# A change to a kernel

A Trainium2 kernel in raw Bass. Each change is traced through the code before it is run; then its result is given, and at the end why.

## The inputs

From the reference program:

~~~python
D_MODEL = 1024
BATCH = 1
SEQ = 1024
DEPTH = 1
DEC_BATCH = 8
DEC_SEQ = 16
PAST_LEN = 512
CHUNK = 64
RMS_EPS = 1e-6
L2_EPS = 1e-6
A_HEADS = 8
A_HEAD_DIM = 64
A_WIDTH = A_HEADS * A_HEAD_DIM
A_PREV_CHUNKS = 8
A_REACH = A_PREV_CHUNKS * CHUNK
A_BAND = A_REACH + CHUNK
MAX_REL = 128
B_HEADS = 4
B_DK = 128
B_DV = 128
B_KW = B_HEADS * B_DK
B_VW = B_HEADS * B_DV
B_CONV_CH = 2 * B_KW + B_VW
CONV_WIDTH = 4
D_FF = 4 * D_MODEL
IN_SPLIT_SIZES = (A_WIDTH, A_WIDTH, A_WIDTH, B_CONV_CH, B_VW, B_HEADS, B_HEADS, D_MODEL, D_MODEL)
IN_COLS = sum(IN_SPLIT_SIZES)
kernel_name = "hybrid_chunkband_attn_gated_deltanet_step"
_drawn_inputs = setup_inputs
def setup_inputs(seed: int = 0) -> dict:
    key = jax.random.key(seed)
    ks = jax.random.split(key, 24)
    f32 = jnp.float32
    cache_len = min(A_REACH, PAST_LEN)
    def nrm(k, shape, scale):
        return jax.random.normal(k, shape, f32) * scale
    def gain(k, shape):
        return 1.0 + 0.02 * jax.random.normal(k, shape, f32)
    return {
        'x_prompt': nrm(ks[0], (BATCH, SEQ, D_MODEL), 1.0),
        'x_sample': nrm(ks[1], (DEC_BATCH, DEC_SEQ, D_MODEL), 1.0),
        'cache_attn_k': nrm(ks[2], (DEPTH, DEC_BATCH, cache_len, A_HEADS, A_HEAD_DIM), 1.0),
        'cache_attn_v': nrm(ks[3], (DEPTH, DEC_BATCH, cache_len, A_HEADS, A_HEAD_DIM), 1.0),
        'state_conv': nrm(ks[4], (DEPTH, DEC_BATCH, CONV_WIDTH - 1, B_CONV_CH), 1.0),
        'state_delta': nrm(ks[5], (DEPTH, DEC_BATCH, B_HEADS, B_DK, B_DV), B_DK ** -0.5),
        'norm_mix_pre': gain(ks[6], (DEPTH, D_MODEL)),
        'w_in': nrm(ks[7], (DEPTH, D_MODEL, IN_COLS), D_MODEL ** -0.5),
        'rel_bias': nrm(ks[8], (DEPTH, A_HEADS, 2 * MAX_REL + 1), 0.2),
        'conv_w': nrm(ks[9], (DEPTH, CONV_WIDTH, B_CONV_CH), CONV_WIDTH ** -0.5),
        'a_log': jnp.log(jax.random.uniform(ks[10], (DEPTH, B_HEADS), f32, 1.0, 16.0)),
        'dt_bias': nrm(ks[11], (DEPTH, B_HEADS), 0.1),
        'delta_norm_w': gain(ks[12], (DEPTH, B_DV)),
        'w_proj_a': nrm(ks[13], (DEPTH, A_WIDTH, D_MODEL), A_WIDTH ** -0.5),
        'w_proj_b': nrm(ks[14], (DEPTH, B_VW, D_MODEL), B_VW ** -0.5),
        'w_out': nrm(ks[15], (DEPTH, D_MODEL, D_MODEL), D_MODEL ** -0.5),
        'norm_mix_post': gain(ks[16], (DEPTH, D_MODEL)),
        'norm_mlp_pre': gain(ks[17], (DEPTH, D_MODEL)),
        'w_up': nrm(ks[18], (DEPTH, D_MODEL, D_FF), D_MODEL ** -0.5),
        'w_down': nrm(ks[19], (DEPTH, D_FF, D_MODEL), D_FF ** -0.5),
        'norm_mlp_post': gain(ks[20], (DEPTH, D_MODEL)),
    }
def setup_inputs(seed=0):
    import zlib
    import numpy as np
    out = dict(_drawn_inputs(seed))
    spreads = {}
    factors = {'dt_bias': 3.915,
     'delta_norm_w': 37.28,
     'norm_mix_post': 10.265,
     'norm_mlp_pre': 37.399,
     'norm_mlp_post': 64.425,
     'rel_bias': 6.114,
     'cache_attn_k': 3.377}
    for name, (base, spread) in spreads.items():
        noise = np.random.default_rng([zlib.crc32(name.encode()), seed]).standard_normal(out[name].shape)
        drawn = base * np.exp(spread * noise) if base else spread * noise
        out[name] = __import__('jax').numpy.asarray(drawn.astype(out[name].dtype))
    for name, factor in factors.items():
        out[name] = (out[name] * factor).astype(out[name].dtype)
    return out
~~~

## The kernel

This version passes the check below. Parts that the changes do not touch are left out, as marked.

~~~python
import math
from contextlib import ExitStack
import concourse.bass as bass
from concourse import mybir
ALU = mybir.AluOpType
ACT = mybir.ActivationFunctionType
AX = mybir.AxisListType
F32 = mybir.dt.float32
F32R = mybir.dt.float32r
P = 128
D = 1024
DC = D // P
# ... lines 13 to 17 left out
TG, NTG = 384, T // 384
# ... lines 19 to 33 left out
LEVELS = (1, 2, 4, 8, 16, 32)
WRING = 2
SLAB = 4 * DC * P
def bc(ap, at, n):
    a = ap.unsqueeze(at)
    shape = list(a.shape)
    shape[at] = n
    return a.to_broadcast(shape)
# ... lines 42 to 50 left out
    env.sems = []
# ... lines 52 to 57 left out
def slab_memory(env, tag, c):
    return [[c.enter_context(env.nc.sbuf_tensor(f"{tag}_{kind}{i}", [P, DC, P], dt)) for i in range(WRING)]
# ... lines 60 to 63 left out
def split_hi(act, w, i, s, last=None):
# ... lines 65 to 82 left out
def stage_norm_in(env):
# ... lines 84 to 89 left out
    with ExitStack() as c:
# ... lines 91 to 124 left out
        def _(sp):
# ... lines 126 to 146 left out
        def _(act):
            act.wait_ge(const, 1)
            for t in range(NT):
# ... lines 150 to 155 left out
                act.activation(root[:, t:t + 1], ss[:, t:t + 1], ACT.Sqrt, bias=env.eps[:, 0:1],
                               scale=1.0 / D).then_inc(rooted, 1)
# ... lines 158 to 163 left out
        def _(dve):
# ... lines 165 to 179 left out
        def _(pool):
# ... lines 181 to 223 left out
        def _(pe):
# ... lines 225 to 239 left out
def stage_in_proj(env):
    nc, I = env.nc, env.inp
    with ExitStack() as c:
# ... lines 243 to 252 left out
        at = env.arena
# ... lines 254 to 273 left out
        def _(sp):
# ... lines 275 to 287 left out
        def _(pool):
# ... lines 289 to 298 left out
        def _(act):
# ... lines 300 to 337 left out
        def _(dve):
# ... lines 339 to 353 left out
            steps = 0
# ... lines 355 to 426 left out
        def _(pe):
# ... lines 428 to 453 left out
def stage_attention(env):
# ... lines 455 to 458 left out
    NU = NPT * STEP
# ... lines 460 to 472 left out
    with ExitStack() as c:
        def sb(name, shape):
            return c.enter_context(nc.sbuf_tensor("a_" + name, shape, F32))
# ... lines 476 to 495 left out
        S = [c.enter_context(nc.psum_tensor(f"a_S{i}", [P, 1024], F32)) for i in range(2)]
# ... lines 497 to 523 left out
        STEPS = NU + 6
# ... lines 525 to 527 left out
        def _(sp):
# ... lines 529 to 533 left out
            def load_k(b):
                if b >= 2:
                    sp.wait_ge(tr_made, job["K", 2 * (b - 2) + 1] + 1)
# ... lines 537 to 570 left out
        def _(pool):
# ... lines 572 to 600 left out
        def _(act):
            for n in range(0, NPRE, 2):
                pre_read(act, n, lambda d, x: act.activation(d, x, ACT.Copy), pre_a)
            def tr_out(j):
# ... lines 605 to 622 left out
                act.activation(dst, src, ACT.Copy).then_inc(tr_read, 1)
# ... lines 624 to 635 left out
        def _(dve):
# ... lines 637 to 651 left out
            def soft(u):
# ... lines 653 to 658 left out
                if prompt(u):
                    b, h, n, _ = keys_of(u)
                    W, near = n * P, min(n * P, 2 * P)
                    if W > near:
                        dve.tensor_scalar(x[:, 0:W - near], ps[:, 0:W - near], SC, bias[:, h, 0:1],
                                          ALU.mult, ALU.add).then_inc(s_biased, 1)
# ... lines 665 to 675 left out
                else:
                    W, b = KEYS, u // STEP
                    if b == 0:
                        dve.wait_ge(sb_in, 16 * AH)
                        dve.tensor_copy(bias_own_d, bc(bias_s[:, P:P + TS], 1, NB)).then_inc(bias_made, 1)
                    dve.tensor_scalar(x[:, 0:3 * P], ps[:, 0:3 * P], SC, bias_s[:, 0:1],
                                      ALU.mult, ALU.add).then_inc(s_biased, 1)
                    dve.scalar_tensor_tensor(out=x[:, 3 * P:4 * P], in0=ps[:, 3 * P:4 * P], scalar=SC,
                                             in1=bias_s[:, 0:P], op0=ALU.mult, op1=ALU.add).then_inc(s_biased, 1)
                    if b == 0:
                        dve.wait_ge(bias_made, 3)
                    dve.scalar_tensor_tensor(out=x[:, 4 * P:5 * P], in0=ps[:, 4 * P:5 * P], scalar=SC,
                                             in1=bias_own_b[:, b, :], op0=ALU.mult, op1=ALU.add).then_inc(s_read, 1)
# ... lines 689 to 694 left out
            def recip(u):
# ... lines 696 to 702 left out
                dve.tensor_scalar(x, x, rinv[:, r:r + 1], None, ALU.mult).then_inc(p_scaled, 1)
# ... lines 704 to 734 left out
        def _(pe):
# ... lines 736 to 769 left out
            def scores_stream(u):
                pe.wait_ge(s_read, u - 1)
                ps, b = S[u % 2], u // STEP
                pe.wait_ge(tr_read, job["K", 2 * b + 1] + 1)
# ... lines 774 to 781 left out
            def turn(j):
# ... lines 783 to 794 left out
                else:
                    b, half = divmod(x, 2)
                    pe.wait_ge(k_landed[b % 2], 16 * (b // 2 + 1))
                    for i in range(8):
                        pair, t = 2 * half + i // 4, i % 4
# ... lines 800 to 839 left out
def stage_delta(env):
    nc, I, O_ = env.nc, env.inp, env.out
    L = 64
    NC = NT * 2
    SAMPLE = 2
    GROUPS = [range(a, min(a + 4, NC)) for a in range(0, NC, 4)]
    NG = len(GROUPS)
    def first_token(n):
        return TP + L * n if n < SAMPLE else L * (n - SAMPLE)
    def levels(n):
        return 4 if n < SAMPLE else len(LEVELS)
    def steps(n):
# ... lines 852 to 887 stand in the diff
        if kind == "grp":
# ... lines 889 to 895 stand in the diff
        if kind == "heads":
            return {"mask": ("pool",), "read": ("pe", "dve", "act", "pool"), "out": ("pe", "dve", "act"),
                    "spread": ("dve",), "write": ("pe", "dve")}[s].count(eng)
        return {"mean": ("dve", "act"), "norm": ("dve",)}.get(s, ("pe", "dve")).count(eng)
    place = {}
    for eng in ("pe", "act", "dve", "pool"):
        for kind in ("grp", "prep", "scan", "heads", "fin"):
            for i, item in enumerate(x for x in SCHED if x[0] == kind and has(eng, x)
                                     and not (eng == "act" and x[2] in ("sums", "out"))):
                place[(eng, *item)] = i + 1
    sem = {}
    for eng, what in (("pe", "products"), ("act", "moved"), ("dve", "combined"), ("pool", "masked")):
        for kind in ("grp", "prep", "scan", "heads", "fin"):
            sem[eng, kind], = sems(env, "d", f"{kind}_{what}")
    def wait(e, eng, *item):
        e.wait_ge(sem[eng, item[0]], place[(eng, *item)])
    def did(eng, ins, item):
        ins.then_inc(sem[eng, item[0]], 1)
# ... lines 914 to 921 left out
    z_in, sq_made, sq_read, gates, gsum, gexp, cleared, dstep, osq, own, sent, mem4_made = sems(
# ... lines 923 to 926 left out
    with ExitStack() as c:
        def sb(name, shape):
            return c.enter_context(nc.sbuf_tensor("d_" + name, shape, F32))
        def at(name, shape, offset):
# ... lines 931 to 940 left out
        KQ = [sb(f"kq{i}", [P, 2, 2, L]) for i in range(4)]
        M = [sb(f"m{i}", [P, len(LEVELS), 2, L]) for i in range(4)]
# ... lines 943 to 945 left out
        kbe = [sb(f"kbe{i}", [P, 2, P]) for i in range(4)]
        U0 = [sb(f"u0{i}", [P, 2, P]) for i in range(4)]
# ... lines 948 to 950 left out
        S, Sd = sb("state", [P, 2, 2, P]), sb("state_decayed", [P, 2, 2, P])
# ... lines 952 to 954 left out
        wm_flat, qm_flat = sb("w_masked", [P, 1024]), sb("q_masked", [P, 1024])
        Wm = wm_flat[:, :].rearrange("p (x a r f t) -> p x a r f t", x=2, a=4, r=2, f=2)
        Qm = qm_flat[:, :].rearrange("p (h c r f t) -> p h c r f t", h=HB, c=2, r=2, f=2)
        spread = wm_flat[:, :].rearrange("p (i r v) -> p i r v", i=2, v=P)
        vec = sb("vec", [P, 10, NC, 2])
        eg, er, kn2, r2, s_, negs, nk, bq, ms, rso = (vec[:, i, :, :] for i in range(10))
# ... lines 961 to 968 left out
        B = [c.enter_context(nc.psum_tensor(f"d_B{i}", [P, 512], F32)) for i in range(8)]
        Z0, Z1, Z2, Z7 = B[4:8]
        block = c.enter_context(nc.Block())
        def slot(n):
            return n % 4
# ... lines 974 to 979 left out
        def pairs(ap):
            return ap.rearrange("p (q m) -> p q m", q=2)
# ... lines 982 to 990 left out
        def solved(n):
            return n + 1 - n % 2
        HEADQ = [(cc, p) for cc in range(2) for p in range(2)]
        @block.sync
        def _(sp):
            def conv(g):
                ts = first_token(GROUPS[g][0])
                w = L * len(GROUPS[g])
                sp.dma_start(C[g % 2][:, :, 0:w], env.proj[3 * AW:3 * AW + CONV, ts:ts + w].rearrange(
                    "(c p) t -> p c t", p=P)).then_inc(c_in[g % 2], 16)
            def gate(g):
                for a in range(0, len(GROUPS[g]), 2):
                    ts = first_token(GROUPS[g][a])
                    sp.dma_start(z[:, :, L * a:L * a + 2 * L], env.proj[COL_Z:COL_Z + 4 * P, ts:ts + 2 * L].rearrange(
                        "(c p) t -> p c t", p=P)).then_inc(z_in, 16)
            conv(1)
            for h in range(HB):
# ... lines 1008 to 1016 stand in the diff
                        if k % 2 == 0:
                            wait(sp, "dve", "heads", 3, "write")
                        sp.dma_start(O_["sample_delta"][0, :, h].rearrange("b k v -> k b v"), sh[h][:, :, :]).then_inc(sent, 16)
                    for raw, sem_, m in ((env.raw[0], ahead0, 0), (env.raw[1], ahead1, 1)):
# ... lines 1021 to 1032 stand in the diff
                sp.dma_start(dst[x], S[:, x, :, :]).then_inc(own, 16)
            sp.wait_ge(ahead1, 32)
            sp.wait_ge(sent, 16 * HB)
# ... lines 1036 to 1044 stand in the diff
                    continue
                if kind == "grp":
                    mine = GROUPS[n]
                    if n:
                        wait(pool, "pe", "grp", n - 1, "decay")
                    parts = ((0, 2, 1), (2, 4, 0)) if n == 0 else ((0, len(mine), 0),)
                    for a, b_, k in parts:
                        out = G[:, a:b_, :, :]
# ... lines 1053 to 1067 stand in the diff
                            wait(pool, "pe", "heads", 0, "out")
                        else:
                            wait(pool, "pe", "scan", n - 8, "out")
                    ins = pool.tensor_tensor(QK[n % 8][:, :, :], KQ[k][:, :, 0, :], bc(env.cumc[:, kind_of(n), :], 1, 2),
                                             ALU.mult)
                elif s == "turn":
                    k = slot(n)
                    wait(pool, "dve", "grp", n // 4, "cols")
                    if n >= 4:
                        wait(pool, "dve", "prep", n - 4, "x0")
                    ins = pool.tensor_tensor(S0[k][:, :, :], bc(env.identc[:, :], 1, 2), bc(s_[:, n, :], 2, L), ALU.mult)
                elif kind == "scan":
                    if n == SAMPLE:
                        pool.wait_ge(cleared, 4)
                        pool.wait_ge(gexp, 3)
                    else:
                        wait(pool, "dve", "scan", n - 1, "write")
                    ins = pool.tensor_tensor(Sd[:, :, :, :], S[:, :, :, :], bc(gl_p[:, n - SAMPLE, :, :], 3, P), ALU.mult)
                elif s == "mask":
                    wait(pool, "act", "prep", 1, "solve")
                    pool.wait_ge(cleared, 4)
# ... lines 1089 to 1106 left out
        def _(act):
# ... lines 1108 to 1110 left out
            act.activation(eg, pr, ACT.Exp).then_inc(gexp, 1)
# ... lines 1112 to 1114 left out
            for item in SCHED:
# ... lines 1116 to 1118 left out
                if kind == "grp":
                    mine = GROUPS[n]
                    w = L * len(mine)
                    if s == "decay":
                        wait(act, "pe", *item)
                        if n >= 2:
                            wait(act, "dve", "prep", GROUPS[n - 2][-1], "pair")
                        ins = act.activation(E[n % 2][:, 0:len(mine), :, :].rearrange("p c q i -> p (c q i)"),
                                             Z7[:, 0:2 * w], ACT.Exp)
                    elif s == "sums":
                        for i in range(2):
# ... lines 1130 to 1135 left out
                            elif n:
                                wait(act, "pe", "grp", n - 1, "sums")
# ... lines 1138 to 1140 left out
                    else:
                        wait(act, "pe", *item)
                        cols = Z7[:, 256:256 + 4 * len(mine)].rearrange("p (c k q) -> p c k q", k=2, q=2)
                        ins = act.activation(nk[:, mine[0]:mine[-1] + 1, :], cols[:, :, 1, :], ACT.Sqrt,
                                             bias=env.eps[:, 0:1])
                elif kind == "prep":
                    k = slot(n)
                    wait(act, "pe", *item)
                    if s == "turn":
                        wait(act, "act", "grp", n // 4, "cols")
                        act.wait_ge(gexp, 3)
# ... lines 1152 to 1161 stand in the diff
                        ins = act.activation(DD[k][:, 1, :, :].rearrange("p q m -> p (q m)"), B[k][:, P:2 * P], ACT.Copy)
                    elif s == "solve":
                        for m in (n - 1, n):
                            if m >= 8:
                                if m - 8 < SAMPLE:
                                    wait(act, "pool", "heads", 0, "mask")
                                    wait(act, "dve", "heads", 0, "read")
                                else:
                                    wait(act, "pe", "scan", m - 8, "read")
                                    wait(act, "dve", "scan", m - 8, "read")
                            ins = act.activation(WU[m % 8][:, :], B[slot(m)][:, :], ACT.Copy)
                    else:
                        ins = act.activation(X[k][:, :, :].rearrange("p q m -> p (q m)"), B[k][:, 0:P], ACT.Copy)
                elif kind == "scan" and s == "read":
                    wait(act, "pe", *item)
                    if n >= SAMPLE + 2:
                        wait(act, "dve", "scan", n - 2, "out")
                    else:
                        wait(act, "dve", "heads", 0, "out")
# ... lines 1181 to 1198 left out
                else:
                    mine = GROUPS[n]
# ... lines 1201 to 1204 left out
                    act.wait_ge(z_in, 16 * sum(len(GROUPS[i]) // 2 for i in range(n + 1)))
                    ins = act.activation(z[:, :, 0:w], z[:, :, 0:w], ACT.Silu)
                    if n == 1:
                        act.wait_ge(ahead0, 32)
                        act.activation(env.hi0[:, :, :], env.raw[0][:, :, :], ACT.Copy).then_inc(ahead_hi, 1)
                did("act", ins, item)
        @block.vector
        def _(dve):
# ... lines 1213 to 1227 left out
            for item in SCHED:
# ... lines 1229 to 1231 left out
                if kind == "grp":
                    mine = GROUPS[n]
                    tiles = slice(mine[0], mine[-1] + 1)
                    w = L * len(mine)
                    if s == "sums":
                        wait(dve, "pe", *item)
                        if n:
                            wait(dve, "pe", "grp", n - 1, "cols")
                        ins = dve.tensor_copy(rows[:, 0:w], Z7[:, 0:w])
                    else:
                        wait(dve, "act", *item)
                        cols = Z7[:, 256:256 + 4 * len(mine)].rearrange("p (c k q) -> p c k q", k=2, q=2)
                        dve.tensor_scalar(bq[:, tiles, :], cols[:, :, 0, :], EPS, 128.0 * EPS, ALU.add, ALU.mult)
                        step(dve.tensor_scalar(kn2[:, tiles, :], cols[:, :, 1, :], EPS, None, ALU.add))
                        step(dve.reciprocal(r2[:, tiles, :], kn2[:, tiles, :]))
                        step(dve.tensor_tensor(s_[:, tiles, :], r2[:, tiles, :], beta[:, tiles, :], ALU.mult))
                        ins = dve.tensor_scalar(negs[:, tiles, :], s_[:, tiles, :], -1.0, None, ALU.mult)
                elif kind == "prep":
                    k = slot(n)
                    wait(dve, "pe", *item)
# ... lines 1252 to 1258 stand in the diff
                        wait(dve, "act", *item)
                        if n >= 8 + SAMPLE:
                            wait(dve, "pe", "scan", n - 8, "write")
                        elif n >= 8:
# ... lines 1263 to 1268 stand in the diff
                        wait(dve, "pool", "prep", n, "turn")
                        if n >= 4:
                            wait(dve, "pe", "prep", n - 4, f"{last_level(n - 4)}a")
                        for p in range(2):
                            ins = dve.scalar_tensor_tensor(out=DD[k][:, 0, p, :], in0=B[k][:, p * L:p * L + L],
                                                           scalar=negs[:, n, p:p + 1], in1=S0[k][:, p, :],
                                                           op0=ALU.mult, op1=ALU.add)
                    else:
                        j = int(s[0])
                        if j == 1:
                            wait(dve, "act", "prep", n, "x0t")
                            wait(dve, "dve", "prep", n, "x0")
                        else:
                            wait(dve, "dve", "prep", n, f"{j - 1}b")
# ... lines 1283 to 1285 left out
                elif kind == "scan":
                    wait(dve, "pe", *item)
                    if s == "read":
                        wait(dve, "act", "prep", solved(n), "solve")
                        if n >= SAMPLE + 2:
                            wait(dve, "pe", "scan", n - 2, "out")
                        else:
                            wait(dve, "pe", "heads", 0, "out")
                            wait(dve, "dve", "heads", 3, "spread")
                        ins = dve.tensor_tensor(vn[:, n % 2, :, :], U_of(n), pairs(Z0[:, 0:256]), ALU.subtract)
                    elif s == "write":
                        wait(dve, "pool", "scan", n, "read")
                        for x, src in ((0, Z2[:, 0:256]), (1, Z0[:, 256:512])):
                            ins = dve.tensor_tensor(S[:, x, :, :], Sd[:, x, :, :], pairs(src), ALU.add)
                    else:
                        wait(dve, "act", "scan", n, "read")
                        if n >= 8:
                            wait(dve, "pe", "fin", n // 4 - 2, "turn1")
                        ins = dve.tensor_tensor(o[n // 4 % 2][:, slot(n), :, :], t1[:, n % 2, :, :], pairs(Z1[:, 256:512]), ALU.add)
                elif kind == "heads":
                    if s == "read":
                        wait(dve, "pe", *item)
                        wait(dve, "act", "prep", 1, "solve")
                        for cc in range(2):
                            ins = dve.tensor_tensor(vn[:, cc, :, :], U_of(cc), pairs(Z0[:, 256 * cc:256 * cc + 256]), ALU.subtract)
                    elif s == "out":
                        wait(dve, "pe", *item)
                        wait(dve, "act", "heads", 0, "read")
                        ins = dve.tensor_tensor(o[0][:, 0:2, :, :].rearrange("p c q v -> p (c q v)"),
                                                t1[:, :, :, :].rearrange("p c q v -> p (c q v)"), Z1[:, :], ALU.add)
                    elif s == "spread":
                        cc, p = HEADQ[n]
                        if n == 0:
                            wait(dve, "pe", "heads", 0, "read")
                            wait(dve, "dve", "heads", 0, "read")
                            dve.wait_ge(mem4_made, 1)
                        if n >= 2:
                            wait(dve, "pe", "heads", n - 2, "write")
                        ins = dve.tensor_tensor(spread[:, n % 2, :, :], bc(vn[:, cc, p, :], 1, 4), bc(mem4[:, :], 2, P), ALU.mult)
                    else:
                        cc, p = HEADQ[n]
                        wait(dve, "pe", *item)
                        wait(dve, "pool", "heads", 0, "read")
# ... lines 1329 to 1331 left out
                else:
                    mine = GROUPS[n]
                    tiles = slice(mine[0], mine[-1] + 1)
                    ob_ = o[n % 2][:, 0:len(mine), :, :].rearrange("p c q v -> p (c q) v")
                    if s == "mean":
                        dve.wait_ge(osq, 2 * mine[-1] + 2)
                        wait(dve, "dve", "grp", n, "cols")
                        ins = dve.scalar_tensor_tensor(out=rso[:, tiles, :], in0=ms[:, tiles, :], scalar=1.0 / DK,
                                                       in1=bq[:, tiles, :], op0=ALU.mult, op1=ALU.add)
                    elif s == "norm":
                        wait(dve, "act", "fin", n, "mean")
# ... lines 1343 to 1355 left out
        def _(pe):
# ... lines 1357 to 1363 left out
            for item in SCHED:
# ... lines 1365 to 1367 left out
                if kind == "grp":
                    mine = GROUPS[n]
# ... lines 1370 to 1372 left out
                    if s == "decay":
                        wait(pe, "pool", *item)
                        parts = ((0, 2, 1), (2, 4, 0)) if n == 0 else ((0, len(mine), 0),)
# ... lines 1376 to 1392 left out
                elif kind == "prep":
                    k, b = slot(n), B[slot(n)]
                    Cn = chunk_c(n)
                    if s == "pair":
# ... lines 1397 to 1400 left out
                        if n >= 4:
                            wait(pe, "act", "prep", solved(n - 4), "solve")
# ... lines 1403 to 1406 left out
                    elif s == "turn":
                        wait(pe, "dve", "prep", n, "pair")
# ... lines 1409 to 1413 left out
                    elif s == "x0":
                        wait(pe, "dve", "prep", n, "turn")
                        wait(pe, "pool", "prep", n, "turn")
                        for x, p in XP:
                            ins = pe.matmul(b[half(x), p * L:p * L + L], M[k][half(x), 0, p, :], S0[k][half(x), p, :],
                                            start=True, stop=True)
                    elif s == "x0t":
                        wait(pe, "dve", "prep", n, "x0")
                        for x, p in XP:
                            ins = pe.matmul(b[half(x), P + p * L:P + p * L + L], DD[k][half(x), 0, p, :],
                                            env.ident[half(x), half(x)], start=True, stop=True)
                    elif s.endswith("a"):
                        j = int(s[0])
# ... lines 1427 to 1432 stand in the diff
                                            start=True, stop=True)
                    elif s.endswith("b"):
                        wait(pe, "act", "prep", n, s[0] + "a")
                        for i in range(0 if int(s[0]) < last_level(n) else 1, 2):
                            for x, p in XP:
                                lhs, rhs = (DD[k][:, 1, p, :], X[k][:, p, :])[::1 - 2 * i]
                                a = P + i * P + p * L
                                ins = pe.matmul(b[half(x), a:a + L], lhs[half(x), :], rhs[half(x), :], start=True, stop=True)
# ... lines 1441 to 1446 stand in the diff
                            for x, p in XP:
                                a = ((m % 2) * 2 + p) * L
                                pe.matmul(B[slot(n - 1) + x][:, a:a + L], kbe[km][half(x), p, :], DD[km][half(x), 1, p, :],
                                          start=True, stop=True)
                            for x, p in XP:
                                ins = pe.matmul(B[km][half(x), 256 + p * P:256 + p * P + P], DD[km][half(x), 1, p, :],
                                                U0[km][half(x), p, :], start=True, stop=True)
                elif kind == "scan":
                    if s == "read":
                        wait(pe, "act", "prep", solved(n), "solve")
                        if n == SAMPLE:
                            pe.wait_ge(cleared, 4)
                            wait(pe, "dve", "heads", 3, "write")
                            wait(pe, "dve", "heads", 0, "out")
                        else:
                            wait(pe, "dve", "scan", n - 1, "write")
                        for x, p in XP:
                            pe.matmul(Z0[half(x), p * P:p * P + P], W_of(n, x, p), S[:, x, p, :], start=True, stop=True)
                        if n > SAMPLE:
                            wait(pe, "dve", "scan", n - 1, "out")
                        for x, p in XP:
                            ins = pe.matmul(Z1[half(x), p * P:p * P + P], chunk_c(n)[:, 2 * p + x, tok(n)], S[:, x, p, :],
                                            start=True, stop=True)
                    elif s == "write":
                        wait(pe, "dve", "scan", n, "read")
                        wait(pe, "dve", "prep", n, "turn")
                        for x, p in XP:
                            dst = Z0[:, 256 + p * P:256 + p * P + P] if x else Z2[:, p * P:p * P + P]
# ... lines 1475 to 1481 stand in the diff
                elif kind == "heads":
                    if s == "read":
                        wait(pe, "pool", "heads", 0, "mask")
                        pe.wait_ge(st_l, 16 * HB)
                        pe.wait_ge(gexp, 3)
                        for Z, mine in ((Z0, lambda x, cc, p: Wm[:, x, 2 * cc + p, :, :, :]),
                                        (Z1, lambda x, cc, p: Qm[:, 2 * p + x, cc, :, :, :])):
                            for cc, p in HEADQ:
                                for r in range(2):
                                    for f in range(2):
                                        for x in range(2):
                                            a = (2 * cc + p) * P
                                            ins = pe.matmul(Z[64 * x + 32 * f:64 * x + 32 * f + 32, a:a + P], mine(x, cc, p)[:, r, f, :],
                                                            sh[2 * p + x][:, 4 * cc + 2 * f + r, :], start=r == 0, stop=r == 1,
                                                            skip_group_check=True)
# ... lines 1497 to 1503 stand in the diff
                                ins = pe.matmul(Z1[half(x), a:a + P], QK[cc][half(x), p, :], vn[half(x), cc, p, :], start=True, stop=True)
                    else:
                        cc, p = HEADQ[n]
                        wait(pe, "dve", "heads", n, "spread")
                        if n:
                            wait(pe, "dve", "heads", n - 1, "write")
                        for x in range(2):
                            ins = pe.matmul((Z2, Z0)[x][:, :], kd[cc][half(x), p, :],
                                            spread[half(x), n % 2, :, :].rearrange("p r v -> p (r v)"), start=True, stop=True)
                else:
                    i = int(s[4])
                    mine = GROUPS[n]
                    shared_free(pe, item)
                    wait(pe, "dve", "fin", n, "norm")
# ... lines 1518 to 1522 left out
def stage_tail(env):
# ... lines 1524 to 1562 left out
    with ExitStack() as c:
        where = env.tail_at
        def at(name, shape, dt=F32, offset=None):
# ... lines 1566 to 1589 left out
        gate = [at(f"gates{i}", [P, 2, TG]) for i in range(G4)]
# ... lines 1591 to 1607 left out
        B = [c.enter_context(nc.psum_tensor(f"t_B{i}", [P, 512], F32)) for i in range(8)]
        block = c.enter_context(nc.Block())
        def flat(t):
# ... lines 1611 to 1631 left out
        def _(sp):
# ... lines 1633 to 1635 left out
            def load(n):
# ... lines 1637 to 1650 left out
                else:
                    sp.dma_start(flat(dst), w_down[2 * key[1] + key[2]]).then_inc(sem, 16)
# ... lines 1653 to 1712 left out
        def _(pool):
            def split(n):
# ... lines 1715 to 1717 left out
                pool.tensor_tensor(flat(lo), flat(raw[n % 2]), flat(h).bitcast(F32), ALU.subtract).then_inc(lo_made, 1)
# ... lines 1719 to 1767 left out
        def _(act):
            def split(n):
# ... lines 1770 to 1781 left out
                act.activation(flat(made_in(key)[0]), flat(raw[n % 2]), ACT.Copy).then_inc(hi_made, 1)
# ... lines 1783 to 1786 left out
            def sigmoid(i):
                act.wait_ge(g_in[i % G4], 32 * (i // G4 + 1))
                act.activation(gate[i % G4][:, :, :], gate[i % G4][:, :, :], ACT.Sigmoid).then_inc(sig, 1)
            def merged_high(i):
                m, g = MSTEP[i]
                act.wait_ge(m_sum, i + 1)
                act.activation(mh[:, m, group(g)], gate[i % G4][:, 0, :], ACT.Copy).then_inc(mh_made, 1)
# ... lines 1794 to 1812 left out
            def root(total, out, scale, bias, sem):
                act.activation(out, total, ACT.Sqrt, bias=bias, scale=scale).then_inc(sem, 1)
# ... lines 1815 to 1856 left out
            def hidden(key):
# ... lines 1858 to 1863 left out
                act.activation(x[:, :], B[5 + e % 3][:, 0:TG], ACT.Relu).then_inc(up_read, 1)
# ... lines 1865 to 1867 left out
                act.activation(f_hi[j % 2][a][:, group(g)], x[:, :], ACT.Copy).then_inc(f_hi_made, 1)
# ... lines 1869 to 1897 left out
        def _(dve):
# ... lines 1899 to 1905 left out
            for i, (m, g) in enumerate(MSTEP):
# ... lines 1907 to 1909 left out
                for k in range(2):
                    dve.tensor_tensor(x[:, k, :], x[:, k, :], B[2 * g + k][:, 0:TG], ALU.mult).then_inc(m_free, 1)
# ... lines 1912 to 1917 left out
            dve.tensor_scalar(ssb, ss0, 1.0 / D, EPS, ALU.mult, ALU.add).then_inc(base, 1)
            def first(t):
# ... lines 1920 to 1929 left out
                for src, a in ((bank_o[t % 3][:, :], 512), (y0[:, t, :], 0)):
                    dve.scalar_tensor_tensor(out=y[:, a:a + 512], in0=src, scalar=rs1[:, t:t + 1],
                                             in1=gain1[:, a:a + 512], op0=ALU.mult, op1=ALU.mult).then_inc(y_made, 1)
# ... lines 1933 to 1986 left out
        def _(pe):
# ... lines 1988 to 2003 left out
            def turn(t):
# ... lines 2005 to 2055 left out
            def down(j):
                pe.wait_ge(lo_made, slab["d", j, 1])
                pe.wait_ge(f_lo_made, 6 * j + 6)
                for d in range(ND):
# ... lines 2060 to 2066 left out
                    for a in range(2):
                        h, lo = (flat(x) for x in made_in(("d", j, a)))
                        cols = slice(512 * half, 512 * half + 512)
# ... lines 2070 to 2086 left out
def build(nc, inp, out):
    with ExitStack() as ctx:
        env = Env()
        env.nc, env.inp, env.out, env.sems = nc, inp, out, []
        def sb(name, shape, dt=F32, c=ctx):
            return c.enter_context(nc.sbuf_tensor(name, shape, dt))
        env.ident = sb("ident", [P, P])
        env.eps = sb("eps", [P, 1])
        env.gains = sb("gains", [P, 1, DC])
        env.proj = nc.dram_tensor("proj", [sum(NSLAB) * P, T], F32).ap()
        env.resid = nc.dram_tensor("resid", [NT, P, D], F32).ap()
        env.arena = (nc.sbuf_base + 31) // 32 * 32
        env.both = sb("oa_ob", [P, DC, T])
        env.oa, env.ob = env.both[:, 0:4, :], env.both[:, 4:8, :]
        env.ob_at = env.arena + DC * T // 2 * 4
        env.tail_at = env.arena + DC * T * 4
        top = nc.sbuf_usable_end // 32 * 32 - 4 * SLAB
        env.raw = [nc.alloc_sbuf_tensor_at(f"t_raw{i}", [P, DC, P], F32, offset=top + i * SLAB) for i in range(2)]
        env.hi0, env.lo0 = (nc.alloc_sbuf_tensor_at(f"t_{kind}0", [P, DC, P], F32R, offset=top + (2 + i) * SLAB)
                            for i, kind in enumerate(("hi", "lo")))
        env.top = top
        with ExitStack() as mix:
# ... lines 2109 to 2125 left out
            with ExitStack() as qkv:
                with ExitStack() as xc:
# ... lines 2128 to 2132 left out
                    env.q, env.k, env.v = (
                        qkv.enter_context(nc.sbuf_tensor(n, [P, 4, T], F32, side="right")) for n in ("q", "k", "v"))
# ... lines 2135 to 2163 left out
~~~

## The check

Each version is built for the chip and then run in the instruction-level simulator with its race detector on. The run must end, and the outputs must be finite and agree with the reference within bounds. A version can fail by a data race, a semaphore race, a deadlock, NaN or inf, wrong values, a read of memory that it has not written, or a refusal by the build. The simulator fills memory that was never written with NaN and refuses most reads of bytes that still belong to an earlier tile. The race detector takes semaphore waits and drains, with what follows from them, as order. Queue order serves between TensorE's matmuls and transposes, except in the row-tile case below; on another engine it does not order a compute instruction's write after an earlier compute instruction's read, whatever the distance. It also counts as data races, when nothing orders them, two engines on one PSUM bank and 32-partition quadrant, reads included; two matmuls from different row tiles of one tiling mode into one bank and quadrant; and two Pool instructions in which different Q7 cores both read or both write the same 16 partitions, the cores being counted from each operand's start partition. A wait on an engine's compute instruction covers its earlier compute instructions. Most reads of SBUF or PSUM bytes last written under another tensor's name are refused, padding included.

## Change 1, to the kernel above

~~~diff
--- before.py
+++ after.py
@@ -852,36 +852,50 @@
         return (["pair", "turn", "x0", "x0t"] + [f"{j}{x}" for j in range(1, levels(n)) for x in "ab"]
                 + (["solve"] if n % 2 else []))
     STEPS = ["pair", "turn", "x0", "x0t"] + [f"{j}{x}" for j in range(1, len(LEVELS)) for x in "ab"] + ["solve"]
-    def scans(g):
-        return [("scan", n, x) for n in GROUPS[g] if n >= SAMPLE for x in ("read", "write", "out")]
+    def scan_places(g):
+        out = {}
+        ns = [n for n in GROUPS[g] if n >= SAMPLE]
+        at = 0 if len(ns) == 4 or g + 1 == NG else 2
+        for i, n in enumerate(ns):
+            out.setdefault(STEPS[at + 2 * i], []).append(("scan", n, "read"))
+            out.setdefault(STEPS[at + 2 * i + 1], []).append(("scan", n, "write"))
+            out.setdefault(STEPS[at + 2 * i + 2], []).append(("scan", n, "out"))
+        return out
     def finals(g):
         return [("fin", g, x) for x in ["mean", "norm"] + [f"turn{i}" for i in range(len(GROUPS[g]) // 2)]]
+    def between(g):
+        out = {s: [] for s in STEPS}
+        if g == 0:
+            out["3b"] += [("prep", 1, "solve")]
+            out["4a"] += [("heads", 0, "mask")]
+            out["4b"] += [("heads", 0, "read")]
+            out["5a"] += [("heads", 0, "out"), ("heads", 0, "spread")]
+            out["5b"] += [("heads", 0, "write"), ("heads", 1, "spread")]
+            out["solve"] += [("heads", 1, "write"), ("heads", 2, "spread")]
+        if g == 1:
+            out["pair"] += [("heads", 2, "write"), ("heads", 3, "spread")]
+            out["turn"] += [("heads", 3, "write")]
+        if g:
+            for s, items in scan_places(g - 1).items():
+                out[s] = items[::-1] + out[s] if len(items) > 1 else out[s] + items
+            for s, item in zip(("3b", "4b", "5a", "5b"), finals(g - 1)):
+                out[s].append(item)
+        if g + 1 < NG:
+            out["2b"].append(("grp", g + 1, "decay"))
+            out["5a"].append(("grp", g + 1, "sums"))
+            out["solve"].append(("grp", g + 1, "cols"))
+        return out
     def schedule():
-        out = [("grp", 0, "decay"), ("grp", 0, "sums")]
+        out = [("grp", 0, "decay"), ("grp", 0, "sums"), ("grp", 0, "cols")]
         for g, mine in enumerate(GROUPS):
-            other = []
-            if g == 1:
-                other += [("heads", 0, "mask"), ("heads", 0, "read"), ("heads", 0, "out")]
-                for k in range(4):
-                    other += [("heads", k, "spread"), ("heads", k, "write")]
-            if g:
-                other += scans(g - 1)
-            if g + 1 < NG:
-                other.insert(min(3, len(other)), ("grp", g + 1, "decay"))
-            if g >= 2:
-                other += finals(g - 2)
-            per = -(-len(other) // (len(STEPS) - 1))
-            for k, s in enumerate(STEPS):
-                out += [("prep", n, s) for n in mine if s in steps(n)]
-                if s == "pair":
-                    out.append(("grp", g, "cols"))
-                for _ in range(per):
-                    if other:
-                        out.append(other.pop(0))
-            out += other
-            if g + 1 < NG:
-                out.append(("grp", g + 1, "sums"))
-        return out + finals(NG - 2) + scans(NG - 1) + finals(NG - 1)
+            more = between(g)
+            for s in STEPS:
+                out += [("prep", n, s) for n in mine if s in steps(n) and not (n == 1 and s == "solve")]
+                out += more[s]
+        last = GROUPS[-1]
+        for n in last:
+            out += [("scan", n, "read"), ("scan", n, "write"), ("scan", n, "out")]
+        return out + finals(NG - 1)
     SCHED = schedule()
     def has(eng, item):
         kind, n, s = item
@@ -889,7 +903,7 @@
             return {"decay": ("pool", "pe", "act"), "sums": ("act", "pe", "dve"), "cols": ("pe", "act", "dve")}[s].count(eng)
         if kind == "prep":
             return {"pair": ("pe", "dve", "pool"), "turn": ("pe", "act", "dve", "pool"), "x0": ("pe", "dve"),
-                    "x0t": ("pe", "act"), "solve": ("pe", "act")}.get(
+                    "x0t": ("pe", "act", "pool"), "solve": ("pe", "act")}.get(
                         s, ("pe", "act") if s.endswith("a") else ("pe", "dve")).count(eng)
         if kind == "scan":
             return {"read": ("pe", "dve", "act", "pool"), "write": ("pe", "dve"), "out": ("pe", "dve", "act")}[s].count(eng)
@@ -1008,9 +1022,8 @@
                 sp.dma_start(sh[h][:, :, :], I["state_delta"][0, :, h].rearrange("b k v -> k b v")).then_inc(st_l, 16)
             gate(0)
             for g in range(2, NG):
+                wait(sp, "pool", "heads", 0, "mask")
                 wait(sp, "pe", "scan", GROUPS[g - 2][-1], "read")
-                if g == 2:
-                    wait(sp, "pool", "heads", 0, "mask")
                 conv(g)
                 if g == 2:
                     for k, h in enumerate((0, 2, 1, 3)):
@@ -1021,12 +1034,10 @@
                         for k, name in enumerate(("w_proj_a", "w_proj_b")):
                             sp.dma_start(raw[:, 4 * k:4 * k + 4, :], I[name].rearrange("l (c p) n -> p (l c) n", p=P)[
                                 :, :, m * P:(m + 1) * P]).then_inc(sem_, 16)
-                if g >= 3:
-                    wait(sp, "dve", "fin", g - 3, "turn1")
-                    gate(g - 2)
-            for g in range(NG - 2, NG):
-                wait(sp, "dve", "fin", g - 1, "turn1")
-                gate(g)
+                wait(sp, "dve", "fin", g - 2, "turn1")
+                gate(g - 1)
+            wait(sp, "dve", "fin", NG - 2, "turn1")
+            gate(NG - 1)
             wait(sp, "dve", "scan", NC - 1, "write")
             dst = O_["prompt_delta"].rearrange("l a (q x) k v -> x k (l a q) v", x=2)
             for x in range(2):
@@ -1036,9 +1047,6 @@
             sp.wait_ge(own, 32)
         @block.gpsimd
         def _(pool):
-            pool.memset(S[:, :, :, :].rearrange("p x q v -> p (x q v)"), 0.0).then_inc(cleared, 1)
-            for flat in (wm_flat, qm_flat):
-                pool.memset(flat[:, :], 0.0).then_inc(cleared, 1)
             for item in SCHED:
                 kind, n, s = item
                 if not has("pool", item):
@@ -1053,15 +1061,24 @@
                         ins = pool.tensor_tensor(
                             out.rearrange("p c q i -> p (c q) i"), bc(env.cumc[:, k, :], 1, 2 * (b_ - a)),
                             bc(g_[:, mine[0] + a:mine[0] + b_, :].rearrange("p c q -> p (c q)"), 2, L), ALU.mult)
-                        if (a, b_) != parts[-1][:2]:
+                        if n == 0 and a == 0:
                             ins.then_inc(cleared, 1)
+                    if n == 0:
+                        did("pool", ins, item)
+                        pool.memset(S[:, :, :, :].rearrange("p x q v -> p (x q v)"), 0.0).then_inc(cleared, 1)
+                        for flat in (wm_flat, qm_flat):
+                            pool.memset(flat[:, :], 0.0).then_inc(cleared, 1)
+                        continue
                 elif s == "pair":
-                    k, nl = slot(n), levels(n)
+                    k = slot(n)
                     wait(pool, "dve", *item)
                     if n >= 4:
                         wait(pool, "pe", "prep", n - 4, f"{last_level(n - 4)}a")
                     K = KQ[k][:, :, 1, :]
-                    pool.tensor_tensor(M[k][:, 0:2, :, :], bc(K, 1, 2), bc(env.levc[:, 0:2, :], 2, 2), ALU.mult)
+                    ins = pool.tensor_tensor(M[k][:, 0:2, :, :], bc(K, 1, 2), bc(env.levc[:, 0:2, :], 2, 2), ALU.mult)
+                elif s == "x0t":
+                    k, nl = slot(n), levels(n)
+                    K = KQ[k][:, :, 1, :]
                     pool.tensor_tensor(M[k][:, 2:nl, :, :], bc(K, 1, nl - 2), bc(env.levc[:, 2:nl, :], 2, 2), ALU.mult)
                     if n >= 8:
                         if n - 8 < SAMPLE:
@@ -1152,10 +1169,8 @@
                         if n >= 4:
                             wait(act, "pe", "prep", solved(n - 4), "solve")
                         for p in range(2):
-                            act.activation(U0[k][:, p, :], B[k][:, 256 + p * P:256 + p * P + P], ACT.Copy,
-                                           scale=nk[:, n, p:p + 1])
-                            ins = act.activation(kbe[k][:, p, :], B[k][:, p * P:p * P + P], ACT.Copy,
-                                                 scale=eg[:, n, p:p + 1])
+                            ins = act.activation(U0[k][:, p, :], B[k][:, 256 + p * P:256 + p * P + P], ACT.Copy,
+                                                 scale=nk[:, n, p:p + 1])
                     elif s == "x0t":
                         if n >= 4:
                             wait(act, "pe", "prep", solved(n - 4), "solve")
@@ -1252,7 +1267,7 @@
                     if s == "pair":
                         wait(dve, "act", "grp", n // 4, "decay")
                         if n >= 4:
-                            wait(dve, "pool", "prep", n - 4, "pair")
+                            wait(dve, "pool", "prep", n - 4, "x0t")
                         ins = dve.tensor_tensor(KQ[k][:, :, :, :], B[k][:, 0:256].rearrange("p (q a m) -> p q a m", q=2, a=2),
                                                 bc(E[n // 4 % 2][:, k, :, :], 2, 2), ALU.mult)
                     elif s == "turn":
@@ -1263,6 +1278,9 @@
                             wait(dve, "pe", "heads", 3, "write")
                         if n == 0:
                             dve.wait_ge(gexp, 3)
+                        if n >= 4:
+                            wait(dve, "pe", "prep", solved(n - 4), "solve")
+                        dve.tensor_tensor(kbe[k][:, :, :], pairs(B[k][:, 0:256]), bc(eg[:, n, :], 2, P), ALU.mult)
                         ins = dve.tensor_tensor(kd[n % 8][:, :, :], pairs(B[k][:, 0:256]), bc(er[:, n, :], 2, P), ALU.mult)
                     elif s == "x0":
                         wait(dve, "dve", "grp", n // 4, "cols")
@@ -1427,6 +1445,8 @@
                         if j == 1:
                             wait(pe, "act", "prep", n, "x0t")
                         else:
+                            if j == 2:
+                                wait(pe, "pool", "prep", n, "x0t")
                             wait(pe, "dve", "prep", n, f"{j - 1}b")
                         for x, p in XP:
                             ins = pe.matmul(b[half(x), p * L:p * L + L], M[k][half(x), j, p, :], DD[k][half(x), 0, p, :],
@@ -1441,6 +1461,7 @@
                     else:
                         for m in (n - 1, n):
                             wait(pe, "dve", "prep", m, f"{last_level(m)}b")
+                            wait(pe, "dve", "prep", m, "turn")
                             wait(pe, "act", "prep", m, "turn")
                         for m in (n - 1, n):
                             km = slot(m)
@@ -1475,7 +1496,7 @@
                             ins = pe.matmul(dst, kd[n % 8][half(x), p, :], vn[half(x), n % 2, p, :], start=True, stop=True)
                     else:
                         wait(pe, "act", "scan", n, "read")
-                        wait(pe, "pool", "prep", n, "pair")
+                        wait(pe, "pool", "prep", n, "x0t")
                         for x, p in XP:
                             ins = pe.matmul(Z1[half(x), 256 + p * P:256 + p * P + P], QK[n % 8][half(x), p, :],
                                             vn[half(x), n % 2, p, :], start=True, stop=True)
@@ -1497,7 +1518,7 @@
                     elif s == "out":
                         wait(pe, "dve", "heads", 0, "read")
                         wait(pe, "act", "heads", 0, "read")
-                        wait(pe, "pool", "prep", 1, "pair")
+                        wait(pe, "pool", "prep", 1, "x0t")
                         for cc, p in HEADQ:
                             for x in range(2):
                                 a = (2 * cc + p) * P
~~~

### Trace

**Step 1. The diff, hunk by hunk.**
- Schedule: `scans` becomes `scan_places(g)`. `between(g)` fixes the step after which heads, scan, fin and grp items inside the groups' steps stand. `("grp", 0, "cols")` moves to the front, and `("prep", 1, "solve")` moves to the end of step 3b.
- `has`: "x0t" gains "pool".
- SP: the heads mask wait comes first for every g. `gate` now follows `fin g - 2`.
- Pool: memsets of S, wm_flat and qm_flat move behind the group 0 decay. The `cleared` increment is kept for the first part.
- Pool: the M levels from 2 up and QK move from "pair" to "x0t".
- ACT turn: the kbe write is dropped. DVE turn: kbe is written with eg.
- DVE pair: waits on pool "x0t" of n - 4.
- PE: 2a waits on pool "x0t", solve adds the DVE "turn" wait, and scan out and heads out wait on pool "x0t".

**Step 2. Sizes.** TG = 384 and NTG = T // 384. Line 17 and the definitions of T and NT are left out. The groups are four items each, `GROUPS[0]` is 0..3, and `first_token` gives chunks 0 and 1 to the samples. STEPS has 15 names, in the order pair, turn, x0, x0t, 1a, 1b, 2a, 2b, 3a, 3b, 4a, 4b, 5a, 5b, solve.

**Step 3. `scan_places(0)` by hand.** ns = [2, 3], so the length is 2. There are more groups, so `at = 2`.
- i = 0 (n = 2): STEPS[2] = x0 gets read 2, STEPS[3] = x0t gets write 2, STEPS[4] = 1a gets out 2.
- i = 1 (n = 3): STEPS[4] = 1a gets read 3, STEPS[5] = 1b gets write 3, STEPS[6] = 2a gets out 3.

The list for 1a is [out 2, read 3], in insertion order.

**Step 4. How `between(1)` uses it.** The line is `out[s] = items[::-1] + out[s] if len(items) > 1 else out[s] + items`. The conditional covers the whole sum. For 1a the length is 2, so the list is reversed to [read 3, out 2]. SCHED in group 1 therefore holds scan read 2, write 2, read 3, out 2, write 3, out 3. In the removed `scans(g)` the order was read, write, out for each n.

**Step 5. Does any engine need out 2 before it may pass read 3?** The PE code for "read" is printed and the diff does not touch it:
`for x, p in XP: pe.matmul(Z0[...]...)`, then `if n > SAMPLE: wait(pe, "dve", "scan", n - 1, "out")`, then the Z1 matmuls.
With n = 3 and SAMPLE = 2 the condition holds, so PE waits on the DVE scan semaphore for `place[("dve", "scan", 2, "out")]`.

The DVE scan items in order are read 2 = 1, write 2 = 2, read 3 = 3, out 2 = 4. All three kinds contain "dve" in `has`. PE therefore waits for a value of 4.

**Step 6. Can DVE reach 4 while PE stands there?** Every DVE scan item starts with `wait(dve, "pe", *item)`. The PE places are read 2 = 1, write 2 = 2, read 3 = 3, out 2 = 4. DVE read 3 needs PE scan value 3. The `did` increment of PE read 3 hangs on its last Z1 matmul, which comes after the blocked wait. DVE therefore stops at 2.

Independently of the read item, DVE out 2 needs PE scan value 4. That comes from the QK matmuls of out 2, which PE issues only after read 3. No other instruction raises the DVE scan semaphore, because `sems` gives each (engine, kind) its own. The cycle is closed: PE read 3, DVE read 3 and out 2, PE read 3.

**Step 7. Does a left-out line avoid it?** The heads of the SCHED loops (lines 1229-1231, 1365-1367) are left out. `place` counts in SCHED order, and the `has` filter would skip neither item. The printed loop is `for item in SCHED`. Same-engine instructions after a blocked wait do not overtake it; PE's reorder window pulls only LDWEIGHTS ahead.

**Step 8. The middle groups.** For `scan_places(1)` there are four items and `at = 0`. At x0 the list is [out 4, read 5], reversed to read 5, out 4. The same pattern appears for every n, so the fault does not depend on a boundary case. The closing loop over the last group emits read, write, out and would be sound.

**Step 9. Remaining places: does something fail before scan read 3?**
- `cleared`: one increment in decay part 0, then three memsets, gives 4. The waits ask for 4, so this matches.
- kbe on DVE: the bank B[k] is read by ACT for U0 in the same step. The printed `wait(dve, "act", *item)` orders DVE after ACT, so there is no bank conflict. The overwrite is covered by `wait(dve, "pe", "prep", solved(n - 4), "solve")`. The solve reader has the added `wait(pe, "dve", "prep", m, "turn")`. For eg, the n = 0 wait on gexp 3 stands on DVE.
- M levels from 2: the reader at 2a waits on pool "x0t", and level 1 is ordered before through DVE x0. For reuse, Pool pair n waits on the last "a" matmul of n - 4, and x0t n comes later on the same queue.
- KQ: the overwrite by DVE pair waits on pool "x0t" n - 4.
- Heads in group 0: mask waits on ACT prep 1 solve, which now sits at 3b, before mask at 4a. For n < 2 the last level is 3, so 3b precedes that solve. The reads wait on `mask`. The chain spread k, write k is kept with k up to 3, and write 3 comes in "turn" of group 1, before scan read 2 at x0.
- SP `conv(2)` waits on PE scan 3 read, which never completes. That is a consequence and not a separate cause.

**Step 10. Weighing.** Group 0 and the heads show no fault in the printed lines. The first scan pair in group 1 meets a wait whose increment on DVE needs PE increments that lie behind the wait in the same PE stream. This holds on every timing, whether the build finds the cycle or the simulator stops. A race in left-out lines before that point is possible, but nothing printed shows one. The forecast is a deadlock at PE scan read 3, which waits for DVE scan out 2.

Verdict before the run: it deadlocks (chance of passing: 3 in 100).

### Result

The version deadlocked.

~~~text
DeadlockException: Deadlock detected!
simulate(): machine quiescent with 21 timeline(s) still parked — deadlock:
  Core 0: PE waits for DVE, DVE waits for PE.
  The program has branches, so an instruction said to be still to come may never run.
  Core 0: PE is stuck at I-7097 (Matmult, kernel.py:1489): d_scan_combined (Sem186) is 2 and must be >= 4. DVE I-5793 (TensorTensor, kernel.py:1313) would add 1, but comes 2 instructions after I-5791, where DVE is stuck; 45 more instructions would add to it.
  Core 0: DVE is stuck at I-5791 (EventSemaphore, just before kernel.py:1313): d_scan_products (Sem176) is 2 and must be >= 3. PE I-7100 (Matmult, kernel.py:1489) would add 1, but comes 3 instructions after I-7097, where PE is stuck; 45 more instructions would add to it.
  Core 0: SP is stuck at I-4702 (DMACopy, kernel.py:1013): d_scan_products (Sem176) is 2 and must be >= 3. PE I-7100 (Matmult, kernel.py:1489) would add 1, but comes 3 instructions after I-7097, where PE is stuck; 45 more instructions would add to it.
  Core 0: PL is stuck at I-4826 (EventSemaphore, just before kernel.py:1078): d_prep_combined (Sem185) is 40 and must be >= 61. DVE I-5800 (TensorTensor, 
~~~

## Trying a fix

Steps 4 to 6 found this fault: PE at line 1489 holds `d_scan_combined` 2 and needs 4 (DVE out 2), while DVE needs `d_scan_products` 3 (PE read 3). A repair must schedule out before the next read, because both use bank Z1.

~~~diff
--- before.py
+++ after.py
@@ -878,5 +878,5 @@
         if g:
             for s, items in scan_places(g - 1).items():
-                out[s] = items[::-1] + out[s] if len(items) > 1 else out[s] + items
+                out[s] = items + out[s] if len(items) > 1 else out[s] + items
             for s, item in zip(("3b", "4b", "5a", "5b"), finals(g - 1)):
                 out[s].append(item)
~~~

Insertion order gives out 2, then read 3, in every group, so the wait in read names an item already issued. The other printed scan, heads and fin waits also name earlier items. The new risk is what the deadlock hid: the finals stand between the grp decay, sums and cols items, and their use of the shared bank rests on `shared_free`, which is left out. A pass is more likely than not. Chance of passing: 72 in 100.

The patched version passed the check.

The pass confirms that the schedule change cures the cycle with every wait kept; the patched version was not run on a chip. It gives up only the early issue of the next chunk's read. No other printed place needs mending.

The cause's "must schedule out before the next read" is too strong: read 3's Z1 matmuls alone could follow out 2. The forecast guessed that the left-out `shared_free` covers the moved finals, and the run found no fault there.

## Why change 1 failed

The rule that decides comes from the code and the message: an increment must not stand behind a wait that needs it. Before the change, `scans(g)` emitted read, write, out for each chunk, so the awaited out always stood earlier. A chip would hang too (not run), because by the Trainium skill's TensorE page matmuls stay in program order and only weight loads are pulled ahead.

The trace in hindsight. The forecast was right, and for the real cause: steps 4 to 6 decided it.

Step 2, "The groups are four items each", is false. T is 1024 + 128 = 1152, and the message's 2 done + 1 + 45 more gives 48 scan items, so 16 scans and NC = 18: the last group has two.

Step 8, "The same pattern appears for every n", is false. The swap skips the first chunk of each group: out 3 stands in 2a of group 1, before read 4 in group 2.

Steps 6 and 7 rested on left-out lines (`sems` and the loop heads). The message settles both for this case, with separate semaphores 176 and 186 and the predicted stall. Step 9 found no other fault in the printed lines, and the patched version's pass agrees.

To carry over. When a change reorders items that every engine walks in one shared order, take each wait inside an item on another item and check whether the awaited item stands earlier in that order. Where it stands later, the wait is sound only if the engine that produces it can get there without anything that stands behind the wait.
